# A change to a kernel

A Trainium2 kernel in Tile for eight cores. Each change is traced through the code before it is run; then its result is given, and at the end why.

## The inputs

From the reference program:

~~~python
D_MODEL = 1024
BATCH = 1
SEQ = 256
DEPTH = 2
D_MIX = 2 * D_MODEL
D_SSD = D_MIX // 2
SSD_HEAD_DIM = 64
SSD_HEADS = D_SSD // SSD_HEAD_DIM
SSD_GROUPS = 2
SSD_HEADS_PER_GROUP = SSD_HEADS // SSD_GROUPS
SSD_STATE = 128
SSD_CHUNK = 128
CONV_WIDTH = 4
D_CONV = D_SSD + 2 * SSD_GROUPS * SSD_STATE
D_SGU = D_MIX - D_SSD
SGU_HEAD_DIM = 128
SGU_HEADS = D_SGU // SGU_HEAD_DIM
SGU_CHUNK = 128
D_IN_PROJ = D_SSD + D_CONV + SSD_HEADS + 2 * D_SGU
D_FF = 3584
N_EXPERTS = 8
TOP_K = 2
N_DENSE = (DEPTH + 1) // 2
N_MOE = DEPTH // 2
EPS = 1e-6
kernel_name = 'hymba_style_ssd_gmlp_moe_trunk'
_drawn_inputs = setup_float32
def setup_float32(seed: int = 0) -> dict:
    key = jax.random.key(0)
    ks = jax.random.split(key, 24)
    f32 = jnp.float32
    def nrm(k, shape, scale):
        return jax.random.normal(k, shape, f32) * scale
    def gain(k, shape):
        return 1.0 + 0.02 * jax.random.normal(k, shape, f32)
    dt0 = jnp.exp(jax.random.uniform(ks[5], (DEPTH, SSD_HEADS), f32, np.log(1e-3), np.log(1e-1)))
    dt_bias = dt0 + jnp.log(-jnp.expm1(-dt0))
    a_log = jnp.log(jax.random.uniform(ks[6], (DEPTH, SSD_HEADS), f32, 1.0, 16.0))
    return {
        'x': jax.random.normal(ks[0], (BATCH, SEQ, D_MODEL), f32),
        'norm_mix_g': gain(ks[1], (DEPTH, D_MODEL)),
        'w_in': nrm(ks[2], (DEPTH, D_MODEL, D_IN_PROJ), D_MODEL ** -0.5),
        'conv_w': nrm(ks[3], (DEPTH, CONV_WIDTH, D_CONV), CONV_WIDTH ** -0.5),
        'conv_b': nrm(ks[4], (DEPTH, D_CONV), 0.02),
        'dt_bias': dt_bias,
        'a_log': a_log,
        'd_skip': gain(ks[7], (DEPTH, SSD_HEADS)),
        'ssd_norm_g': gain(ks[8], (DEPTH, D_SSD)),
        'sgu_norm_g': gain(ks[9], (DEPTH, D_SGU)),
        'sgu_norm_b': nrm(ks[10], (DEPTH, D_SGU), 0.02),
        'w_spatial': nrm(ks[11], (DEPTH, SGU_HEADS, SGU_CHUNK, SGU_CHUNK), SGU_CHUNK ** -0.5),
        'b_spatial': gain(ks[12], (DEPTH, SGU_HEADS, SGU_CHUNK)),
        'sgu_out_g': gain(ks[13], (DEPTH, D_SGU)),
        'w_out': nrm(ks[14], (DEPTH, D_MIX, D_MODEL), D_MIX ** -0.5),
        'norm_ffn_g': gain(ks[15], (DEPTH, D_MODEL)),
        'ffn_w_gate': nrm(ks[16], (N_DENSE, D_MODEL, D_FF), D_MODEL ** -0.5),
        'ffn_w_up': nrm(ks[17], (N_DENSE, D_MODEL, D_FF), D_MODEL ** -0.5),
        'ffn_w_down': nrm(ks[18], (N_DENSE, D_FF, D_MODEL), D_FF ** -0.5),
        'moe_w_router': nrm(ks[19], (N_MOE, D_MODEL, N_EXPERTS), D_MODEL ** -0.5),
        'moe_w_gate': nrm(ks[20], (N_MOE, N_EXPERTS, D_MODEL, D_FF), D_MODEL ** -0.5),
        'moe_w_up': nrm(ks[21], (N_MOE, N_EXPERTS, D_MODEL, D_FF), D_MODEL ** -0.5),
        'moe_w_down': nrm(ks[22], (N_MOE, N_EXPERTS, D_FF, D_MODEL), D_FF ** -0.5),
        'final_norm_g': gain(ks[23], (D_MODEL,)),
    }
def setup_float32(seed=0):
    import zlib
    import numpy as np
    out = dict(_drawn_inputs(seed))
    spreads = {}
    factors = {'d_skip': 2.914, 'sgu_norm_g': 4.143, 'sgu_norm_b': 2.927, 'final_norm_g': 2.905}
    for name, (base, spread) in spreads.items():
        noise = np.random.default_rng([zlib.crc32(name.encode()), seed]).standard_normal(out[name].shape)
        drawn = base * np.exp(spread * noise) if base else spread * noise
        out[name] = __import__('jax').numpy.asarray(drawn.astype(out[name].dtype))
    for name, factor in factors.items():
        out[name] = (out[name] * factor).astype(out[name].dtype)
    return out
def setup_inputs():
    return {k: jnp.asarray(v).astype(jnp.bfloat16) for k, v in setup_float32(0).items()}
~~~

## The kernel

This version passes the check below. Parts that the changes do not touch are left out, as marked.

~~~python
from concourse import mybir
import concourse.bass as bass
from concourse.masks import make_identity
AX = ("core_a", "core_b", "hbm")
G = [list(range(8))]
bf = mybir.dt.bfloat16
f32 = mybir.dt.float32
i32 = mybir.dt.int32
ALU = mybir.AluOpType
ACT = mybir.ActivationFunctionType
X = mybir.AxisListType.X
EPS = 1e-6
# ... lines 13 to 18 left out
        "w_spatial": (None, AX, None, None), "b_spatial": (None, AX, None),
        "ffn_w_gate": (None, None, AX), "ffn_w_up": (None, None, AX), "ffn_w_down": (None, AX, None),
        "moe_w_router": (None, AX, None),
        "moe_w_gate": (None, None, None, AX), "moe_w_up": (None, None, None, AX),
        "moe_w_down": (None, None, AX, None),
        "final_norm_g": (AX,),
    }
def kernel(tc, ins, outs):
    nc = tc.nc
    V, S, PE, PL = nc.vector, nc.scalar, nc.tensor, nc.gpsimd
    out = outs[0]
    with (
        tc.sbuf_pool(name="const", bufs=1) as cp,
        tc.sbuf_pool(name="wp", bufs=1) as wp,
        tc.sbuf_pool(name="wk", bufs=1) as wk,
        tc.sbuf_pool(name="sm", bufs=2) as sm,
    ):
        pid = nc.sync.partition_id()
        pida = nc.scalar.partition_id()
        SYNC = mybir.DependencyInfo(mybir.DependencyClass.Sync, mybir.DependencyReason.DATA)
        hist = []
        def wload(o, i):
            d = nc.sync.dma_start(out=o, in_=i)
            if len(hist) >= DEPTH_DMA:
# ... lines 43 to 50 stand in the diff
        S.dma_start(out=prow[0:8], in_=ins["norm_mix_g"][0].rearrange("(k p) -> k p", p=128))
        gof = (pida // 4) * 128
        cw = ins["conv_w"].rearrange("l k c -> (l k) c")
        cb_ = ins["conv_b"]
        S.dma_start(out=xs[:], in_=ins["x"][0].rearrange("(c p) d -> p c d", p=128)[:, :, bass.ds(pida * 128, 128)])
        S.dma_start(out=prow[8:16], in_=cw[:, bass.ds(pida * 128, 128)])
        S.dma_start(out=prow[16:24], in_=cw[:, bass.ds(gof + 1024, 128)])
        S.dma_start(out=prow[24:32], in_=cw[:, bass.ds(gof + 1280, 128)])
        S.dma_start(out=prow[32:34], in_=cb_[:, bass.ds(pida * 128, 128)])
        S.dma_start(out=prow[34:36], in_=cb_[:, bass.ds(gof + 1024, 128)])
        S.dma_start(out=prow[36:38], in_=cb_[:, bass.ds(gof + 1280, 128)])
        S.dma_start(out=prow[48:49], in_=ins["norm_mix_g"][1:2, bass.ds(pida * 128, 128)])
        for r, n in ((38, "ssd_norm_g"), (40, "sgu_norm_g"), (42, "sgu_norm_b"), (44, "sgu_out_g"), (46, "norm_ffn_g")):
            PL.dma_start(out=prow[r:r + 2], in_=ins[n][:, :])
        PL.dma_start(out=prow[49:50], in_=ins["final_norm_g"].rearrange("(a b) -> a b", a=1))
        bcs = cp.tile([128, 12], bf, name="bcs")
        for i, n in enumerate(("dt_bias", "a_log", "d_skip")):
            PL.dma_start(out=bcs[:, 4 * i:4 * i + 4], in_=ins[n].rearrange("a b -> (a b)").partition_broadcast(128))
        bsB = cp.tile([128, 2, 128], bf, name="bsB")
        PL.dma_start(out=bsB[:], in_=ins["b_spatial"].rearrange("l h i -> (l h i)").partition_broadcast(128).rearrange("p (l i) -> p l i", l=2))
        wsr = cp.tile([128, 2, 128], bf, name="wsr")
# ... lines 72 to 78 stand in the diff
            wi = ins["w_in"][l].rearrange("(k p) f -> p k f", p=128)
            for dst, n, off in ((640, 128, pid * 128 + 3600), (768, 2, pid * 2 + 2560), (0, 128, pid * 128 + 1024),
                                (128, 128, goff + 2048), (256, 128, goff + 2304),
                                (384, 128, pid * 128), (512, 128, pid * 128 + 2576)):
                wload(w[:, :, dst:dst + n], wi[:, :, bass.ds(off, n)])
            win.append(w)
        def load_wout(l):
            w = wp.tile([128, 2, 1024], bf, name=f"wout{l}", tag="wout", bufs=2)
            for i in range(2):
# ... lines 88 to 103 stand in the diff
        load_ff(ins["ffn_w_gate"][0], ins["ffn_w_up"][0], ins["ffn_w_down"][0])
        load_mixer(1)
        load_wout(1)
        for e in range(8):
            load_ff(ins["moe_w_gate"][0, e], ins["moe_w_up"][0, e], ins["moe_w_down"][0, e])
        idb = cp.tile([128, 128], bf, name="idb")
        make_identity(nc, idb[:])
        idf = cp.tile([128, 128], f32, name="idf")
        make_identity(nc, idf[:])
        LT = cp.tile([128, 128], f32, name="LT")
        PL.memset(LT[:], 1.0)
        PL.affine_select(LT[:], LT[:], [[1, 128]], ALU.is_ge, 0.0, base=0, channel_multiplier=-1)
        MN = cp.tile([128, 128], f32, name="MN")
        PL.memset(MN[:], 0.0)
# ... lines 118 to 123 stand in the diff
            sh = sm.tile([128, n], i32, name="rsi")
            V.tensor_scalar(sh[:], v[:].bitcast(i32), 1, None, op0=ALU.logical_shift_right)
            y = sm.tile([128, n], f32, name="rsy", bufs=4)
            V.tensor_scalar(y[:].bitcast(i32), sh[:], -1, 0x5F3759DF, op0=ALU.mult, op1=ALU.add)
            a = sm.tile([128, n], f32, name="rsa")
            for _ in range(2):
                V.tensor_mul(a[:], y[:], y[:])
                V.scalar_tensor_tensor(a[:], a[:], -0.5, v[:], op0=ALU.mult, op1=ALU.mult)
                V.scalar_tensor_tensor(y[:], a[:], 1.5, y[:], op0=ALU.add, op1=ALU.mult)
            return y
        def allgather(dst, src):
            with tc.collective(replica_groups=G, shared_outs=[dst[:]], sems=1) as cc:
                (r,) = cc.sems
                s_ = src if isinstance(src, bass.AP) else src[:]
                cc.remote_dma_broadcast_einops(dst[:], s_, remote_sem=r, repeat="R p f -> S p R f")
                cc.wait_inc(r, 16, acquire=[dst[:]])
        def alltoall(dst, src):
            with tc.collective(replica_groups=G, shared_outs=[dst[:]], sems=1) as cc:
                (r,) = cc.sems
                cc.remote_dma_broadcast_einops(dst[:], src[:], remote_sem=r, rearrange="R p S f -> S p R f")
                cc.wait_inc(r, 16, acquire=[dst[:]])
        pp_cm = tc.psum_pool(name="pp", bufs=8)
        pp = pp_cm.__enter__()
        def bank(dt=f32, n=512):
            return pp.tile([128, n], dt, name="ps", tag="ps")
        pb = bank(bf, 1024)
        PE.transpose(pb[:, 0:64], prow[:], idb[0:64, 0:64])
        pc = cp.tile([128, 64], f32, name="pc")
        V.tensor_copy(pc[:], pb[:, 0:64])
        pch = cp.tile([128, 64], f32, name="pch")
        V.tensor_scalar_mul(pch[:], pc[:], 0.5)
        bcf = cp.tile([128, 12], f32, name="bcf")
        V.tensor_copy(bcf[:], bcs[:])
        S.activation(bcf[:, 4:8], bcs[:, 4:8], ACT.Exp)
        V.tensor_scalar_mul(bcf[:, 4:8], bcf[:, 4:8], -1.0)
        dcol = cp.tile([128, 2], f32, name="dcol")
        dsr = bcf[:, 8:12].rearrange("p (l h) -> p h l", h=2)
        V.tensor_scalar_mul(dcol[0:64], dsr[0:64, 0], 0.5)
        V.tensor_scalar_mul(dcol[64:128], dsr[64:128, 1], 0.5)
        wsT = cp.tile([128, 2, 128], bf, name="wsT")
        R = cp.tile([128, 2, 128], f32, name="R")
        pw = bank(bf, 1024)
        for l in range(2):
            PE.transpose(pw[:, l * 128:l * 128 + 128], wsr[:, l], idb[:])
            V.tensor_mul(wsT[:, l], pw[:, l * 128:l * 128 + 128], LT[:])
        pr = bank()
        for l in range(2):
            PE.matmul(pr[:, l * 128:l * 128 + 128], lhsT=oneb[:, 0:128], rhs=wsT[:, l], start=True, stop=True)
            V.scalar_tensor_tensor(R[:, l], pr[:, l * 128:l * 128 + 128], pc[:, 42 + l:43 + l], bsB[:, l], op0=ALU.mult, op1=ALU.add)
        dg = cp.tile([128, 24, 128], bf, name="dg")
        for j in range(24):
            PL.tensor_scalar_mul(dg[:, j], idb[:], pc[:, 8 + j:9 + j])
        cbr = cp.tile([1, 6, 128], bf, name="cbr")
        nc.gpsimd.dma_start(out=cbr[:], in_=prow[32:38, :])
        hres = wk.tile([128, 256], f32, name="hres0", tag="hres", bufs=2)
        px = bank(bf, 1024)
# ... lines 180 to 186 stand in the diff
                for c in range(2):
                    PE.transpose(px[:, kk * 256 + c * 128:kk * 256 + c * 128 + 128], xt[:, c, (2 * k2 + kk) * 128:(2 * k2 + kk + 1) * 128], idb[:])
            for kk in range(2):
                k = 2 * k2 + kk
# ... lines 191 to 197 stand in the diff
            p = bank()
            for j in range(n):
                PE.matmul(p[:, j * 128:j * 128 + 128], lhsT=cols[:, j:j + 1].to_broadcast([128, 128]), rhs=idf[:], start=True, stop=True)
            return p
        def mixer(l, hT, rs):
            w = win[l]
            T = lambda shape, dt, name, bufs=1: wk.tile(shape, dt, name=name, bufs=bufs)
            pv = bank()
            for c in range(2):
                for k in range(8):
                    PE.matmul(pv[:, c * 256:c * 256 + 130], lhsT=hT[:, k, c * 128:c * 128 + 128], rhs=w[:, k, 640:770], start=k == 0, stop=k == 7)
            pT = {}
            rB = None
            for nm, off in (("x", 0), ("B", 128), ("C", 256), ("z", 384), ("u", 512)):
                p = bank()
                for k in range(8):
                    PE.matmul(p[:, 0:256], lhsT=w[:, k, off:off + 128], rhs=hT[:, k, 0:256], start=k == 0, stop=k == 7)
                pT[nm] = p
                if rB is None:
                    rp = rows(rs, 2)
                    rB = T([128, 256], f32, "rB")
                    V.tensor_copy(rB[:], rp[:, 0:256])
            vg = T([128, 2, 128], f32, "vg")
            vst = T([128, 4], f32, "vst")
            for c in range(2):
                S.activation(vg[:, c], pv[:, c * 256:c * 256 + 128], ACT.Gelu, scale=rs[:, c:c + 1], accum_out=vst[:, 2 * c:2 * c + 1])
                jk = sm.tile([128, 128], f32, name="jk")
                V.tensor_tensor_reduce(jk[:], vg[:, c], vg[:, c], 1.0, 0.0, op0=ALU.mult, op1=ALU.add, accum_out=vst[:, 2 * c + 1:2 * c + 2])
# ... lines 226 to 230 left out
            for i, nm in enumerate(("x", "B", "C")):
                V.tensor_mul(xp[:, i, 3:259], pT[nm][:, 0:256], rB[:])
                p = bank()
                for k in range(4):
                    PE.matmul(p[:, 0:256], lhsT=dg[:, i * 8 + l * 4 + k], rhs=xp[:, i, k:k + 256], start=k == 0, stop=False)
                PE.matmul(p[:, 0:256], lhsT=cbr[0:1, 2 * i + l], rhs=oneb[0:1, 0:256], start=False, stop=True)
                th = sm.tile([128, 256], f32, name="th",bufs=1)
                S.activation(th[:], p[:, 0:256], ACT.Tanh, scale=0.5)
                V.scalar_tensor_tensor(xc[:, i], th[:], 1.0, p[:, 0:256], op0=ALU.add, op1=ALU.mult)
            zs = T([128, 256], f32, "zs")
            V.tensor_mul(zs[:], pT["z"][:, 0:256], rB[:])
            th = sm.tile([128, 256], f32, name="th",bufs=1)
            S.activation(th[:], zs[:], ACT.Tanh, scale=0.5)
            V.scalar_tensor_tensor(zs[:], th[:], 1.0, zs[:], op0=ALU.add, op1=ALU.mult)
            us = T([128, 256], f32, "us")
            V.tensor_mul(us[:], pT["u"][:, 0:256], rB[:])
            S.activation(us[:], us[:], ACT.Gelu)
            dtp = T([128, 4], f32, "dtp")
            for c in range(2):
                V.scalar_tensor_tensor(dtp[:, 2 * c:2 * c + 2], pv[:, c * 256 + 128:c * 256 + 130], rs[:, c:c + 1], bcf[:, 2 * l:2 * l + 2], op0=ALU.mult, op1=ALU.add)
            ab = sm.tile([128, 4], f32, name="ab")
            V.scalar_tensor_tensor(ab[:], dtp[:], -1.0, dtp[:], op0=ALU.mult, op1=ALU.max)
            S.activation(ab[:], ab[:], ACT.Exp, scale=-1.0)
            S.activation(ab[:], ab[:], ACT.Ln, bias=1.0)
            V.scalar_tensor_tensor(dtp[:], dtp[:], 0.0, ab[:], op0=ALU.max, op1=ALU.add)
            da = T([128, 4], f32, "da")
            V.tensor_tensor(da[:].rearrange("p (c h) -> p c h", c=2), dtp[:].rearrange("p (c h) -> p c h", c=2), bcf[:, 4 + 2 * l:6 + 2 * l].unsqueeze(1).to_broadcast([128, 2, 2]), op=ALU.mult)
            pcs = bank()
            for j in range(4):
                PE.matmul(pcs[:, j * 128:j * 128 + 128], lhsT=da[:, j:j + 1].to_broadcast([128, 128]), rhs=LT[:], start=True, stop=True)
            pcc = bank()
            PE.matmul(pcc[:, 0:4], lhsT=LT[:], rhs=da[:], start=True, stop=True)
# ... lines 263 to 279 left out
            for c in range(2):
                PE.transpose(ptr[:, c * 128:c * 128 + 128], xc[:, 0, c * 128:c * 128 + 128], idb[:])
            PE.transpose(ptr[:, 256:384], xc[:, 1, 0:128], idb[:])
# ... lines 283 to 289 left out
            S.activation(btk[:], ptr[:, 256:384], ACT.Copy, scale=0.5)
            pcb = bank()
            for c in range(2):
                PE.matmul(pcb[:, c * 128:c * 128 + 128], lhsT=xc[:, 1, c * 128:c * 128 + 128], rhs=xc[:, 2, c * 128:c * 128 + 128], start=True, stop=True)
            sc = T([128, 4, 128], bf, "sc")
            for c in range(2):
                for h in range(2):
                    V.scalar_tensor_tensor(sc[:, 2 * c + h], pcb[:, c * 128:c * 128 + 128], 0.25, DT[:, 2 * c + h], op0=ALU.mult, op1=ALU.mult)
            pst = bank()
            PE.matmul(pst[:, 0:128], lhsT=btk[:], rhs=xde[:], start=True, stop=True)
# ... lines 300 to 302 left out
            for h in range(2):
                V.scalar_tensor_tensor(ce[:, h], xc[:, 2, 128:256], 0.5, ecs[:, h], op0=ALU.mult, op1=ALU.mult)
            py = bank()
            for h in range(2):
                o = py[h * 64:h * 64 + 64]
                PE.matmul(o[:, 0:128], lhsT=xdt[:, 0, h * 64:h * 64 + 64], rhs=sc[:, h], start=True, stop=True)
                PE.matmul(o[:, 128:256], lhsT=xdt[:, 1, h * 64:h * 64 + 64], rhs=sc[:, 2 + h], start=True, stop=False)
                PE.matmul(o[:, 128:256], lhsT=st[:, h * 64:h * 64 + 64], rhs=ce[:, h], start=False, stop=True)
            y = T([128, 2, 256], f32, "y")
            V.scalar_tensor_tensor(y[:, 0], xc[:, 0], dcol[:, l:l + 1], py[:, 0:256], op0=ALU.mult, op1=ALU.add)
            V.tensor_mul(y[:, 0], y[:, 0], zs[:])
            vs = T([128, 4], f32, "vs")
            V.tensor_reduce(vs[:], vsa[:].rearrange("p r s -> p s r"), axis=X, op=ALU.add)
# ... lines 316 to 320 left out
            V.scalar_tensor_tensor(va[:], vs2[:, 1], 1.0 / 1024, va[:], op0=ALU.mult, op1=ALU.subtract)
            V.tensor_scalar_max(va[:], va[:], 0.0)
            rv = rsqrt(va[:], 1.0, 2)
            vn = T([128, 2, 128], bf, "vn")
            pg = bank()
            for c in range(2):
                V.tensor_scalar(vn[:, c], vg[:, c], mu[:, c:c + 1], rv[:, c:c + 1], op0=ALU.subtract, op1=ALU.mult)
                PE.matmul(pg[:, c * 128:c * 128 + 128], lhsT=vn[:, c], rhs=wsT[:, l], start=True, stop=True)
            gt = T([128, 256], f32, "gt")
            V.scalar_tensor_tensor(gt[:].rearrange("p (c i) -> p c i", c=2), pg[:, 0:256].rearrange("p (c i) -> p c i", c=2), pc[:, 40 + l:41 + l], R[:, l].unsqueeze(1).to_broadcast([128, 2, 128]), op0=ALU.mult, op1=ALU.add)
            V.tensor_mul(y[:, 1], gt[:], us[:])
            sq = T([128, 2, 256], bf, "sq")
            pss = bank()
            for i in range(2):
                S.activation(sq[:, i], y[:, i], ACT.Square)
                for c in range(2):
                    PE.matmul(pss[:, 2 * i + c:2 * i + c + 1], lhsT=sq[:, i, c * 128:c * 128 + 128], rhs=oneb[:, 0:1], start=True, stop=True)
            yst = T([128, 4], f32, "yst")
            V.tensor_copy(yst[:, 2:4], pss[:, 2:4])
            V.tensor_scalar_mul(yst[:, 0:2], pss[:, 0:2], 0.25)
            ysa = T([128, 8, 4], f32, "ysa")
            allgather(ysa, yst)
            yss = T([128, 4], f32, "yss")
            V.tensor_reduce(yss[:], ysa[:].rearrange("p r s -> p s r"), axis=X, op=ALU.add)
            ry = rsqrt(yss[:], 1.0 / 1024, 4)
            rp = rows(ry, 4)
# ... lines 347 to 353 stand in the diff
                for mm in range(2):
                    m = 2 * m2 + mm
                    for i in range(2):
                        PE.matmul(p[:, mm * 256:mm * 256 + 256], lhsT=wo[:, i, m * 128:m * 128 + 128], rhs=yn[:, i], start=i == 0, stop=i == 1)
                dst = part[:, 2 * m2:2 * m2 + 2].rearrange("p a b -> p (a b)")
                if m2 % 2:
                    S.copy(dst, p[:])
                else:
                    V.tensor_copy(dst, p[:])
            return part
        def reduce_and_share(part, hres, gcol, name):
            z = wk.tile([128, 8, 256], bf, name="z", bufs=1)
            alltoall(z, part)
            p = bank()
            for r in range(8):
                PE.matmul(p[:, 0:256], lhsT=idb[:], rhs=z[:, r], start=r == 0, stop=r == 7)
            hn = wk.tile([128, 256], f32, name="hn" + name, tag="hres", bufs=2)
            V.tensor_add(hn[:], p[:, 0:256], hres[:])
            pay = wk.tile([128, 260], bf, name="pay", bufs=2)
            V.tensor_scalar_mul(pay[:, 0:256], hn[:], gcol)
            sq = wk.tile([128, 256], bf, name="hsq")
            S.activation(sq[:], hn[:], ACT.Square)
            ps = bank()
# ... lines 377 to 383 stand in the diff
            V.tensor_reduce(ss[:], hT[:, :, 256:260].bitcast(f32).rearrange("p r s -> p s r"), axis=X, op=ALU.add)
            return hn, hT, rsqrt(ss[:], 1.0 / 1024, 2)
        def ffn_up(g, hT, rB, act, scale=None):
            for m in range(4):
                pgu = bank()
                for j in range(2):
                    for k in range(8):
                        PE.matmul(pgu[0:112, j * 256:j * 256 + 256], lhsT=g[:, k, j * 448 + m * 112:j * 448 + m * 112 + 112], rhs=hT[:, k, 0:256], start=k == 0, stop=k == 7)
                gs = wk.tile([112, 256], f32, name="gs", bufs=2)
                V.tensor_mul(gs[:], pgu[0:112, 0:256], rB[0:112])
                sl = wk.tile([112, 256], f32, name="sl", bufs=2)
                S.activation(sl[:], gs[:], ACT.Silu)
                V.tensor_mul(sl[:], sl[:], (rB if scale is None else scale)[0:112])
                V.tensor_mul(act[:, m], pgu[0:112, 256:512], sl[:])
        part = mixer(0, hT, rs)
        hres, hT, rs = reduce_and_share(part, hres, pc[:, 46:47], "a")
        rp = rows(rs, 2)
        rB = wk.tile([128, 256], f32, name="rBf")
# ... lines 402 to 414 stand in the diff
            else:
                V.tensor_copy(dst, p[:])
        hres, hT, rs = reduce_and_share(part, hres, pc[:, 48:49], "b")
# ... lines 418 to 523 stand in the diff
~~~

## The check

Each version is built for the chip and then run in the instruction-level simulator with its race detector on. The run must end, and the outputs must be finite and agree with the reference within bounds. A version can fail by a data race, a semaphore race, a deadlock, NaN or inf, wrong values, a read of memory that it has not written, or a refusal by the build. The simulator fills memory that was never written with NaN and refuses most reads of bytes that still belong to an earlier tile. Tile gives a tile its slot at its first write; tiles of one tag take their slots in the order in which the code first writes them, while other ready work may be reordered; a deadlock over slots is found when the kernel is built.

## Change 1, to the kernel above

~~~diff
--- before.py
+++ after.py
@@ -43,8 +43,8 @@
                 tc.add_manual_dep(d.ins, hist[-DEPTH_DMA].ins.name, SYNC, reason="throttle")
             hist.append(d)
             return d
-        xt = wk.tile([128, 2, 1024], bf, name="xt")
-        wload(xt[:], ins["x"][0].rearrange("(c p) d -> p c d", p=128))
+        xt = wk.tile([128, 8, 256], bf, name="xt", tag="part", bufs=1)[:].rearrange("p (c a) b -> p c (a b)", c=2)
+        wload(xt, ins["x"][0].rearrange("(c p) d -> p c d", p=128))
         xs = wk.tile([128, 2, 128], bf, name="xs")
         prow = cp.tile([64, 128], bf, name="prow")
         V.memset(prow[:], 0.0)
@@ -72,7 +72,7 @@
         PL.dma_start(out=wsr[:], in_=ins["w_spatial"].rearrange("l h i j -> i (l h) j"))
         wrt = cp.tile([128, 8], bf, name="wrt")
         PL.dma_start(out=wrt[:], in_=ins["moe_w_router"][0])
-        win, wout, gu, dn = [], [], [], []
+        win, wout, gu, guf, dn = [], [], [], [], []
         goff = (pid // 4) * 128
         def load_mixer(l):
             w = wp.tile([128, 8, 770], bf, name=f"win{l}", tag="win", bufs=2)
@@ -88,16 +88,24 @@
                 wload(w[:, i, :], ins["w_out"][l][bass.ds(pid * 128 + 1024 * i, 128), :])
             wout.append(w)
         def load_ff(g_, u_, d_):
-            t = wp.tile([128, 8, 896], bf, name=f"gu{len(gu)}", tag="gu", bufs=4)
+            tf = wp.tile([128, 7232], bf, name=f"gu{len(gu)}", tag="gu", bufs=4)
+            t = tf[:, 0:7168].rearrange("p (k f) -> p k f", k=8)
             for h, src in ((0, g_), (448, u_)):
                 r = src.rearrange("(k p) f -> p k f", p=128)
                 for kk in (0, 4):
                     wload(t[:, kk:kk + 4, h:h + 448], r[:, kk:kk + 4, :])
+            PL.memset(tf[:, 7168:7232], 0.0)
             gu.append(t)
-            t = wp.tile([112, 4, 1024], bf, name=f"dn{len(dn)}", tag="dn", bufs=3)
-            r = d_.rearrange("(k p) f -> p k f", p=112)
-            for kk in (0, 2):
-                wload(t[:, kk:kk + 2], r[:, kk:kk + 2])
+            guf.append(tf)
+            t = wp.tile([128, 4, 1024], bf, name=f"dn{len(dn)}", tag="dn", bufs=3)
+            if len(dn) == 0:
+                r = d_.rearrange("(k p) f -> p k f", p=112)
+                for kk in (0, 2):
+                    wload(t[0:112, kk:kk + 2], r[:, kk:kk + 2])
+            else:
+                wload(t[:, 0:3], d_[0:384, :].rearrange("(k p) f -> p k f", p=128))
+                PL.memset(t[64:128, 3], 0.0)
+                wload(t[0:64, 3], d_[384:448, :])
             dn.append(t)
         load_mixer(0)
         load_wout(0)
@@ -118,6 +126,13 @@
         PL.affine_select(MN[:], MN[:], [[1, 128]], ALU.is_ge, -1e30, base=0, channel_multiplier=-1)
         oneb = cp.tile([128, 256], bf, name="oneb")
         V.memset(oneb[:], 1.0)
+        ltb = cp.tile([128, 128], bf, name="ltb")
+        PL.memset(ltb[:], 1.0)
+        PL.affine_select(ltb[:], ltb[:], [[1, 128]], ALU.is_gt, 0.0, base=0, channel_multiplier=-1)
+        iota9 = cp.tile([128, 9], f32, name="iota9")
+        PL.iota(iota9[:], [[1, 9]], base=0, channel_multiplier=0, allow_small_or_imprecise_dtypes=True)
+        iot = cp.tile([128, 512], mybir.dt.float16, name="iot")
+        PL.iota(iot[:], [[1, 512]], base=0, channel_multiplier=0, allow_small_or_imprecise_dtypes=True)
         def rsqrt(src, scale, n, eps=EPS):
             v = sm.tile([128, n], f32, name="rsv")
             V.tensor_scalar(v[:], src, scale, eps, op0=ALU.mult, op1=ALU.add)
@@ -180,7 +195,7 @@
         for c in range(2):
             PE.transpose(px[:, c * 128:c * 128 + 128], xs[:, c], idb[:])
         V.tensor_copy(hres[:], px[:, 0:256])
-        hT = wk.tile([128, 8, 256], bf, name="hT0")
+        hT = wk.tile([128, 8, 146], f32, name="hT0", tag="hT", bufs=2)[:].rearrange("p a b -> p (a b)")[:, 0:1024].bitcast(bf).rearrange("p (k t) -> p k t", k=8)
         for k2 in range(4):
             px = bank(bf, 1024)
             for kk in range(2):
@@ -191,7 +206,7 @@
                 V.tensor_scalar_mul(hT[:, k], px[:, kk * 256:kk * 256 + 256], pc[:, k:k + 1])
         ss0 = sm.tile([128, 2], f32, name="ss0")
         for c in range(2):
-            junk = wk.tile([128, 1024], bf, name="junk", bufs=2)
+            junk = wk.tile([128, 1024], bf, name="junk", bufs=1)
             S.activation(junk[:], xt[:, c], ACT.Square, accum_out=ss0[:, c:c + 1])
         rs = rsqrt(ss0[:], 1.0 / 1024, 2)
         def rows(cols, n, dt=f32):
@@ -347,7 +362,7 @@
             yn = T([128, 2, 256], bf, "yn")
             V.scalar_tensor_tensor(yn[:, 0], y[:, 0], pch[:, 38 + l:39 + l], rp[:, 0:256], op0=ALU.mult, op1=ALU.mult)
             V.scalar_tensor_tensor(yn[:, 1], y[:, 1], pc[:, 44 + l:45 + l], rp[:, 256:512], op0=ALU.mult, op1=ALU.mult)
-            part = wk.tile([128, 8, 256], bf, name=f"part", bufs=1)
+            part = wk.tile([128, 8, 256], bf, name="part", tag="part", bufs=1)
             wo = wout[l]
             for m2 in range(4):
                 p = bank()
@@ -377,7 +392,7 @@
             for c in range(2):
                 PE.matmul(ps[:, c:c + 1], lhsT=sq[:, c * 128:c * 128 + 128], rhs=oneb[:, 0:1], start=True, stop=True)
             V.tensor_copy(pay[:, 256:260].bitcast(f32), ps[:, 0:2])
-            hTf = wk.tile([128, 8, 130], f32, name="hTg", bufs=1)
+            hTf = wk.tile([128, 1168], f32, name="hTg", tag="hT", bufs=2)[:, 0:1040].rearrange("p (r f) -> p r f", r=8)
             allgather(hTf, pay[:].bitcast(f32))
             hT = hTf[:].bitcast(bf)
             ss = sm.tile([128, 2], f32, name="hss")
@@ -402,13 +417,13 @@
         V.tensor_copy(rB[:], rp[:, 0:256])
         act = wk.tile([112, 4, 256], bf, name="act", bufs=2)
         ffn_up(gu[0], hT, rB, act)
-        part = wk.tile([128, 8, 256], bf, name="part", bufs=1)
+        part = wk.tile([128, 8, 256], bf, name="part", tag="part", bufs=1)
         for m2 in range(4):
             p = bank()
             for mm in range(2):
                 m = 2 * m2 + mm
                 for k in range(4):
-                    PE.matmul(p[:, mm * 256:mm * 256 + 256], lhsT=dn[0][:, k, m * 128:m * 128 + 128], rhs=act[:, k], start=k == 0, stop=k == 3)
+                    PE.matmul(p[:, mm * 256:mm * 256 + 256], lhsT=dn[0][0:112, k, m * 128:m * 128 + 128], rhs=act[:, k], start=k == 0, stop=k == 3)
             dst = part[:, 2 * m2:2 * m2 + 2].rearrange("p a b -> p (a b)")
             if m2 % 2:
                 S.copy(dst, p[:])
@@ -418,106 +433,182 @@
         part = mixer(1, hT, rs)
         z = wk.tile([128, 8, 256], bf, name="z", bufs=1)
         alltoall(z, part)
-        p = bank()
-        for r in range(8):
-            PE.matmul(p[:, 0:256], lhsT=idb[:], rhs=z[:, r], start=r == 0, stop=r == 7)
-        h3 = wk.tile([128, 256], f32, name="h3")
-        V.tensor_add(h3[:], p[:, 0:256], hres[:])
-        hg = wk.tile([128, 256], f32, name="hg")
-        V.tensor_scalar_mul(hg[:], h3[:], pc[:, 47:48])
-        sq = wk.tile([128, 256], bf, name="hsq")
-        S.activation(sq[:], h3[:], ACT.Square)
-        wrf = cp.tile([128, 8], f32, name="wrf")
-        V.tensor_copy(wrf[:], wrt[:])
+        wrg = cp.tile([128, 8], f32, name="wrg")
+        V.tensor_scalar_mul(wrg[:], wrt[:], pc[:, 47:48])
+        RB = cp.tile([128, 144], bf, name="RB")
+        V.tensor_copy(RB[:, 0:128], idb[:])
+        V.tensor_copy(RB[:, 128:136], wrg[:])
+        V.tensor_sub(RB[:, 136:144], wrg[:], RB[:, 128:136])
+        RF = cp.tile([128, 144], f32, name="RF")
+        V.memset(RF[:], 0.0)
+        V.tensor_copy(RF[:, 0:128], idf[:])
+        V.tensor_copy(RF[:, 128:136], wrg[:])
+        gffr = bank()
+        PE.matmul(gffr[:, 0:128], lhsT=pc[:, 47:48].to_broadcast([128, 128]), rhs=idf[:], start=True, stop=True)
+        PE.matmul(gffr[:, 128:256], lhsT=pc[:, 49:50].to_broadcast([128, 128]), rhs=idf[:], start=True, stop=True)
+        gB = cp.tile([128, 2, 128], f32, name="gBr")
+        V.tensor_copy(gB[:].rearrange("p a b -> p (a b)"), gffr[:, 0:256])
+        h3t = wk.tile([128, 2, 128], f32, name="h3t")
         pay = wk.tile([128, 292], bf, name="pay3")
-        V.tensor_copy(pay[:, 0:256], hg[:])
-        ps = bank()
-        for c in range(2):
-            PE.matmul(ps[:, c * 9 + 8:c * 9 + 9], lhsT=sq[:, c * 128:c * 128 + 128], rhs=oneb[:, 0:1], start=True, stop=True)
-            PE.matmul(ps[:, c * 9:c * 9 + 8], lhsT=hg[:, c * 128:c * 128 + 128], rhs=wrf[:], start=True, stop=True)
-        V.tensor_copy(pay[:, 256:292].bitcast(f32), ps[:, 0:18])
-        hTf = wk.tile([128, 8, 146], f32, name="hTm")
+        stt = wk.tile([128, 2, 9], f32, name="stt")
+        for c in range(2):
+            p = bank()
+            PE.matmul(p[:, 0:144], lhsT=hres[:, c * 128:c * 128 + 128], rhs=RF[:], start=True, stop=False)
+            for r in range(8):
+                PE.matmul(p[:, 0:144], lhsT=z[:, r, c * 128:c * 128 + 128], rhs=RB[:], start=False, stop=r == 7)
+            V.tensor_mul(pay[:, c * 128:c * 128 + 128], p[:, 0:128], gB[:, 0])
+            jk = sm.tile([128, 128], f32, name="jk")
+            S.activation(jk[:], p[:, 0:128], ACT.Square, accum_out=stt[:, c, 8:9])
+            S.copy(stt[:, c, 0:8], p[:, 128:136])
+            V.tensor_add(stt[:, c, 0:8], stt[:, c, 0:8], p[:, 136:144])
+            S.copy(h3t[:, c], p[:, 0:128])
+        V.tensor_copy(pay[:, 256:292].bitcast(f32), stt[:].rearrange("p c s -> p (c s)"))
+        hTf = wk.tile([128, 8, 146], f32, name="hTm", tag="hT", bufs=2)
         allgather(hTf, pay[:].bitcast(f32))
-        hT = hTf[:].bitcast(bf)
+        hk = hTf[:].bitcast(bf)
         lg = wk.tile([128, 2, 9], f32, name="lg")
-        V.tensor_reduce(lg[:].rearrange("p c s -> p (c s)"), hT[:, :, 256:292].bitcast(f32).rearrange("p r s -> p s r"), axis=X, op=ALU.add)
+        V.tensor_reduce(lg[:].rearrange("p c s -> p (c s)"), hk[:, :, 256:292].bitcast(f32).rearrange("p r s -> p s r"), axis=X, op=ALU.add)
+        mx = wk.tile([128, 2, 8], f32, name="mx")
+        mi = wk.tile([128, 2, 8], mybir.dt.uint32, name="mi")
+        for c in range(2):
+            V.max(mx[:, c], lg[:, c, 0:8])
+            V.max_index(mi[:, c], mx[:, c], lg[:, c, 0:8])
+        mif = wk.tile([128, 2, 2], f32, name="mif")
+        V.tensor_copy(mif[:], mi[:, :, 0:2])
+        io = iota9[:].unsqueeze(1).unsqueeze(1).to_broadcast([128, 2, 2, 9])
+        mb_ = mif[:].unsqueeze(3).to_broadcast([128, 2, 2, 9])
+        OH = wk.tile([128, 2, 2, 9], bf, name="OH")
+        GT = wk.tile([128, 2, 2, 9], bf, name="GT")
+        V.tensor_tensor(OH[:], io, mb_, op=ALU.is_equal)
+        V.tensor_tensor(GT[:], io, mb_, op=ALU.is_gt)
+        pos = bank()
+        for c in range(3):
+            o = pos[:, c * 9:c * 9 + 9]
+            seq = [(oneb[:, 0:128], GT[:, a, b]) for a in range(2) for b in range(2)]
+            if c < 2:
+                seq += [(ltb[:], OH[:, c, b]) for b in range(2)]
+            if c == 1:
+                seq += [(oneb[:, 0:128], OH[:, 0, b]) for b in range(2)]
+            for q, (a, b) in enumerate(seq):
+                PE.matmul(o, lhsT=a, rhs=b, start=q == 0, stop=q == len(seq) - 1)
+        offf = wk.tile([128, 9], f32, name="offf")
+        V.tensor_copy(offf[:], pos[:, 18:27])
+        offi = wk.tile([128, 9], i32, name="offi")
+        V.tensor_copy(offi[:], pos[:, 18:27])
+        ncf = wk.tile([128, 8], f32, name="ncf")
+        V.tensor_sub(ncf[:], offf[:, 1:9], offf[:, 0:8])
+        nci = wk.tile([128, 8], i32, name="nci")
+        V.tensor_scalar_max(nci[:], ncf[:], 1.0)
+        pr_ = wk.tile([128, 2, 2, 9], f32, name="pr_")
+        V.tensor_tensor(pr_[:], OH[:], pos[:, 0:18].rearrange("p (c e) -> p c e", c=2).unsqueeze(2).to_broadcast([128, 2, 2, 9]), op=ALU.mult)
+        sl4 = wk.tile([128, 2, 2], f32, name="sl4")
+        V.tensor_reduce(sl4[:], pr_[:], axis=X, op=ALU.add)
+        OB = wk.tile([128, 2, 512], bf, name="OB")
+        o2 = wk.tile([128, 2, 512], bf, name="o2")
+        for c in range(2):
+            V.tensor_scalar(o2[:, c], iot[:], sl4[:, c, 1:2], None, op0=ALU.is_equal)
+            V.scalar_tensor_tensor(OB[:, c], iot[:], sl4[:, c, 0:1], o2[:, c], op0=ALU.is_equal, op1=ALU.add)
         rs = rsqrt(lg[:, :, 8], 1.0 / 1024, 2)
-        gates = wk.tile([128, 2, 8], f32, name="gates")
-        iota8 = cp.tile([128, 8], f32, name="iota8")
-        PL.iota(iota8[:], [[1, 8]], base=0, channel_multiplier=0, allow_small_or_imprecise_dtypes=True)
-        for c in range(2):
-            lgs = sm.tile([128, 8], f32, name="lgs")
-            V.tensor_scalar_mul(lgs[:], lg[:, c, 0:8], rs[:, c:c + 1])
-            mx = sm.tile([128, 8], f32, name="mx")
-            mi = sm.tile([128, 8], mybir.dt.uint32, name="mi")
-            V.max(mx[:], lgs[:])
-            V.max_index(mi[:], mx[:], lgs[:])
-            mif = sm.tile([128, 8], f32, name="mif")
-            V.tensor_copy(mif[:], mi[:])
-            w2 = sm.tile([128, 2], f32, name="w2")
-            V.tensor_sub(w2[:, 0:1], mx[:, 0:1], mx[:, 1:2])
-            S.activation(w2[:, 0:1], w2[:, 0:1], ACT.Sigmoid)
-            V.tensor_scalar(w2[:, 1:2], w2[:, 0:1], -1.0, 1.0, op0=ALU.mult, op1=ALU.add)
-            oh = sm.tile([128, 8], f32, name="oh")
-            V.tensor_scalar(oh[:], iota8[:], mif[:, 1:2], w2[:, 1:2], op0=ALU.is_equal, op1=ALU.mult)
-            V.tensor_scalar(gates[:, c], iota8[:], mif[:, 0:1], w2[:, 0:1], op0=ALU.is_equal, op1=ALU.mult)
-            V.tensor_add(gates[:, c], gates[:, c], oh[:])
-            V.tensor_scalar_mul(gates[:, c], gates[:, c], rs[:, c:c + 1])
-        rp = rows(rs, 2)
-        rB = wk.tile([128, 256], f32, name="rBf")
-        V.tensor_copy(rB[:], rp[:, 0:256])
+        htn = wk.tile([128, 8, 146], f32, name="htn", tag="hT", bufs=2)[:].rearrange("p a b -> p (a b)")[:, 0:1024].bitcast(bf).rearrange("p (c k t) -> p c k t", c=2, k=8)
+        V.tensor_scalar_mul(htn[:, 0], hk[:, :, 0:128], rs[:, 0:1])
+        S.activation(htn[:, 1], hk[:, :, 128:256], ACT.Copy, scale=rs[:, 1:2])
+        XT = wp.tile([128, 8, 770], bf, name="XT", tag="win", bufs=2)
+        PL.memset(XT[:, :, 512:768], 0.0)
+        for k in range(8):
+            p = bank()
+            for c in range(2):
+                PE.matmul(p[:], lhsT=htn[:, c, k], rhs=OB[:, c], start=c == 0, stop=c == 1)
+            if k % 2:
+                S.copy(XT[:, k, 0:512], p[:])
+            else:
+                V.tensor_copy(XT[:, k, 0:512], p[:])
+        dl = wk.tile([128, 2], f32, name="dl")
+        V.tensor_sub(dl[:], mx[:, :, 0], mx[:, :, 1])
+        V.tensor_mul(dl[:], dl[:], rs[:])
+        w2 = wk.tile([128, 2, 2], f32, name="w2")
+        for j in range(2):
+            S.activation(w2[:, :, j], dl[:], ACT.Sigmoid, scale=1.0 if j == 0 else -1.0)
+        GS = wk.tile([128, 4, 256], bf, name="GS")
+        for c in range(2):
+            V.tensor_scalar(OB[:, c], iot[:], sl4[:, c, 0:1], w2[:, c, 0:1], op0=ALU.is_equal, op1=ALU.mult)
+            V.scalar_tensor_tensor(OB[:, c], o2[:, c], w2[:, c, 1:2], OB[:, c], op0=ALU.mult, op1=ALU.add)
+        for b in range(4):
+            p = bank(bf, 1024)
+            for c in range(2):
+                PE.transpose(p[:, c * 128:c * 128 + 128], OB[:, c, b * 128:b * 128 + 128], idb[:])
+            V.tensor_copy(GS[:, b], p[:, 0:256])
+        nregs, offr = [], []
+        for e in range(8):
+            nv = nc.values_load(nci[0:1, e:e + 1], engines=[mybir.EngineType.PE], min_val=1, max_val=256)
+            sr = PE.shape_register(e)
+            PE.move_shape([sr], [[(1, nv)]])
+            nregs.append(sr)
+            offr.append(nc.values_load(offi[0:1, e:e + 1], engines=[mybir.EngineType.DVE, mybir.EngineType.Activation], min_val=0, max_val=512))
+        zo = wp.tile([128, 8, 770], bf, name="zo", tag="win", bufs=2)
+        for e in range(8):
+            g, d = guf[1 + e], dn[1 + e]
+            xe = wp.tile([128, 2, 1024], bf, name="xe", tag="wout", bufs=2)[:].rearrange("p a (b c) -> p (a b) c", b=4)
+            V.tensor_copy(xe, XT[:, :, bass.ds(offr[e], 256)])
+            act = wk.tile([128, 4, 256], bf, name="act", bufs=2)
+            for h in range(2):
+                pgt, put = bank(), bank()
+                for ps, c0 in ((pgt, 0), (put, 448)):
+                    for m in range(2):
+                        f = 2 * h + m
+                        for k in range(8):
+                            PE.matmul(ps[:, m * 256:m * 256 + 256].shape_from_register(nregs[e]), lhsT=g[:, k * 896 + c0 + f * 128:k * 896 + c0 + f * 128 + 128],
+                                      rhs=xe[:, k].shape_from_register(nregs[e]), start=k == 0, stop=k == 7)
+                sl = wk.tile([128, 512], f32, name="slm", bufs=2)
+                S.activation(sl[:], pgt[:], ACT.Silu)
+                V.tensor_mul(act[:, 2 * h:2 * h + 2].rearrange("p a b -> p (a b)"), put[:], sl[:])
+            for m2 in range(4):
+                p = bank()
+                for mm in range(2):
+                    m = 2 * m2 + mm
+                    for k in range(4):
+                        PE.matmul(p[:, mm * 256:mm * 256 + 256].shape_from_register(nregs[e]), lhsT=d[:, k, m * 128:m * 128 + 128],
+                                  rhs=act[:, k].shape_from_register(nregs[e]), start=k == 0, stop=k == 3)
+                dst = zo[:, 2 * m2:2 * m2 + 2, bass.ds(offr[e], 256)]
+                src = p[:].rearrange("p (a b) -> p a b", a=2)
+                if m2 % 2:
+                    S.copy(dst, src)
+                else:
+                    V.tensor_copy(dst, src)
+        zr = wk.tile([128, 8, 512], bf, name="zr")
+        with tc.collective(replica_groups=G, shared_outs=[zr[:]], sems=1) as cc:
+            (r,) = cc.sems
+            cc.remote_dma_broadcast_einops(zr[:], zo[:, :, 0:512], remote_sem=r, rearrange="R p S f -> S p R f")
+            cc.wait_inc(r, 16, acquire=[zr[:]])
+        py = bank()
+        for b in range(4):
+            for r in range(8):
+                PE.matmul(py[:, b * 128:b * 128 + 128], lhsT=zr[:, r, b * 128:b * 128 + 128], rhs=idb[:], start=r == 0, stop=r == 7)
+        yb = wk.tile([128, 512], bf, name="yb")
+        V.tensor_copy(yb[:], py[:])
+        pay = wk.tile([128, 2, 130], bf, name="pay4")
+        h4 = wk.tile([128, 2, 128], f32, name="h4")
+        st4 = wk.tile([128, 2], f32, name="st4")
+        for c in range(2):
+            p = bank()
+            for b in range(4):
+                PE.matmul(p[:, 0:128], lhsT=GS[:, b, c * 128:c * 128 + 128], rhs=yb[:, b * 128:b * 128 + 128], start=b == 0, stop=b == 3)
+            V.tensor_add(h4[:, c], p[:, 0:128], h3t[:, c])
+            jk = sm.tile([128, 128], f32, name="jk")
+            S.activation(jk[:], h4[:, c], ACT.Square, accum_out=st4[:, c:c + 1])
+            V.tensor_mul(pay[:, c, 0:128], h4[:, c], gB[:, 1])
+        V.tensor_copy(pay[:, :, 128:130].bitcast(f32), st4[:].unsqueeze(2))
+        fin = wk.tile([128, 1168], f32, name="fin", tag="hT", bufs=2)[:, 0:1040].rearrange("p (r f) -> p r f", r=8)
+        with tc.collective(replica_groups=G, shared_outs=[fin[:]], sems=1) as cc:
+            (r,) = cc.sems
+            cc.remote_dma_broadcast_einops(fin[:], pay[:].bitcast(f32).rearrange("p c f -> p (c f)"), remote_sem=r, repeat="R p f -> S p R f")
+            cc.wait_inc(r, 16, acquire=[fin[:]])
+        f4 = fin[:].bitcast(bf).rearrange("p r (c f) -> p r c f", c=2)
+        ss = sm.tile([128, 2], f32, name="hss")
+        for c in range(2):
+            V.tensor_reduce(ss[:, c:c + 1], f4[:, :, c, 128:130].bitcast(f32).rearrange("p r s -> p (r s)"), axis=X, op=ALU.add)
+        rs = rsqrt(ss[:], 1.0 / 1024, 2)
+        o = wk.tile([128, 8, 146], f32, name="o", tag="hT", bufs=2)[:].rearrange("p a b -> p (a b)")[:, 0:1024].bitcast(bf).rearrange("p (c t) -> p c t", c=2)
+        for c in range(2):
+            V.tensor_scalar_mul(o[:, c].rearrange("p (r f) -> p r f", r=8), f4[:, :, c, 0:128], rs[:, c:c + 1])
+            nc.sync.dma_start(out=out[0, c * 128:c * 128 + 128, :], in_=o[:, c])
         pp_cm.__exit__(None, None, None)
-        with tc.psum_pool(name="pa", bufs=1) as pa, tc.psum_pool(name="pq", bufs=3) as pq:
-            pp = pq
-            acc = [pa.tile([128, 512], f32, name=f"acc{i}") for i in range(4)]
-            for e in range(8):
-                rp = pq.tile([128, 512], f32, name="ps", tag="ps")
-                for c in range(2):
-                    PE.matmul(rp[:, c * 128:c * 128 + 128], lhsT=gates[:, c, e:e + 1].to_broadcast([128, 128]), rhs=idf[:], start=True, stop=True)
-                gB = wk.tile([128, 256], f32, name="gB", bufs=2)
-                V.tensor_copy(gB[:], rp[:, 0:256])
-                act = wk.tile([112, 4, 256], bf, name="act", bufs=2)
-                ffn_up(gu[1 + e], hT, rB, act, gB)
-                d = dn[1 + e]
-                for m in range(8):
-                    for k in range(4):
-                        PE.matmul(acc[m // 2][:, (m % 2) * 256:(m % 2) * 256 + 256], lhsT=d[:, k, m * 128:m * 128 + 128], rhs=act[:, k],
-                                  start=e == 0 and k == 0 and m % 2 == 0, stop=e == 7 and k == 3 and m % 2 == 1, skip_group_check=True)
-            part = wk.tile([128, 8, 256], bf, name="part", bufs=1)
-            for m2 in range(4):
-                dst = part[:, 2 * m2:2 * m2 + 2].rearrange("p a b -> p (a b)")
-                if m2 % 2:
-                    S.copy(dst, acc[m2][:])
-                else:
-                    V.tensor_copy(dst, acc[m2][:])
-            z = wk.tile([128, 8, 256], bf, name="z", bufs=1)
-            alltoall(z, part)
-            p = pq.tile([128, 512], f32, name="ps", tag="ps")
-            for r in range(8):
-                PE.matmul(p[:, 0:256], lhsT=idb[:], rhs=z[:, r], start=r == 0, stop=r == 7)
-            h4 = wk.tile([128, 256], f32, name="h4")
-            V.tensor_add(h4[:], p[:, 0:256], h3[:])
-            sq = wk.tile([128, 256], bf, name="hsq")
-            S.activation(sq[:], h4[:], ACT.Square)
-            V.tensor_scalar_mul(h4[:], h4[:], pc[:, 49:50])
-            pay = wk.tile([128, 2, 130], bf, name="pay4")
-            pt = pq.tile([128, 512], f32, name="ps", tag="ps")
-            for c in range(2):
-                PE.transpose(pt[:, c * 128:c * 128 + 128], h4[:, c * 128:c * 128 + 128], idf[:])
-                PE.matmul(pt[:, 256 + c:257 + c], lhsT=sq[:, c * 128:c * 128 + 128], rhs=oneb[:, 0:1], start=True, stop=True)
-            V.tensor_copy(pay[:, :, 0:128], pt[:, 0:256].rearrange("p (c f) -> p c f", c=2))
-            V.tensor_copy(pay[:, :, 128:130].bitcast(f32), pt[:, 256:258].unsqueeze(2))
-            fin = wk.tile([128, 8, 130], f32, name="fin")
-            with tc.collective(replica_groups=G, shared_outs=[fin[:]], sems=1) as cc:
-                (r,) = cc.sems
-                cc.remote_dma_broadcast_einops(fin[:], pay[:].bitcast(f32).rearrange("p c f -> p (c f)"), remote_sem=r, repeat="R p f -> S p R f")
-                cc.wait_inc(r, 16, acquire=[fin[:]])
-            f4 = fin[:].bitcast(bf).rearrange("p r (c f) -> p r c f", c=2)
-            ss = sm.tile([128, 2], f32, name="hss")
-            for c in range(2):
-                V.tensor_reduce(ss[:, c:c + 1], f4[:, :, c, 128:130].bitcast(f32).rearrange("p r s -> p (r s)"), axis=X, op=ALU.add)
-            rs = rsqrt(ss[:], 1.0 / 1024, 2)
-            o = wk.tile([128, 2, 1024], bf, name="o")
-            for c in range(2):
-                V.tensor_scalar_mul(o[:, c].rearrange("p (r f) -> p r f", r=8), f4[:, :, c, 0:128], rs[:, c:c + 1])
-                nc.sync.dma_start(out=out[0, c * 128:c * 128 + 128, :], in_=o[:, c])
~~~

### Trace

1. Hunks in order.
 - `xt` moves to tag `part` (bufs=1) as a rearranged view.
 - `guf` list added.
 - `load_ff`: gate/up tile becomes `[128, 7232]` with a zeroed tail. `dn` becomes 128 partitions, MoE rows in blocks of 128, 128, 128, 64, with a zeroed half block.
 - Constants `ltb`, `iota9`, `iot` added.
 - `hT0`, `hTg`, `hTm`, `htn`, `fin`, `o` share tag `hT` (bufs=2). `junk` has one buffer.
 - Dense down projection slices `dn[0][0:112]`.
 - MoE is rewritten: router in token layout, sorted slots, `XT`/`zo` in tag `win`, `xe` in tag `wout`, matmuls whose column count comes from a shape register, an all-to-all of 512 slots, a combine through `GS`, and the final gather.

2. Tag `part`: `xt` is first written by the x load and last read by the transposes and the `junk` activations. `part` of mixer 0 is written much later and depends on those results. Tile releases `xt` after all its readers. The slot closes.

3. Tag `hT`, two slots of 8*146*4 = 4672 B (1168*4 is the same). Order: `hT0` slot 0, gather "a" slot 1, gather "b" slot 0, `hTm` slot 1, `htn` slot 0, `fin` slot 1, `o` slot 0. "b" needs `hT0` finished (mixer 0); `hTm` needs "a" finished (dense FFN); `htn` needs "b" finished (mixer 1) and reads `hTm`, in the other slot; `fin` follows the last read of `hTm`; `o` reads `fin` and replaces `htn`. No tile needs its own slot's successor, so no cycle.

4. Weight tails. The highest lhsT column is k=7, c0=448, f=3: 7*896+448+384 = 7104, ending at 7232, exactly the tile width; `PL.memset(tf[:, 7168:7232], 0.0)` covers the tail. The gate block f=3 takes columns 384..511, so its partitions 64..127 are up columns; the up block f=3 runs into the next k. Both are finite, and `PL.memset(t[64:128, 3], 0.0)` kills them in the down product. The down rows are 384+64 = 448, the core's shard of 3584. Correct.

5. Could the new Pool memsets deadlock? The memset for `gu4` needs `gu0` released, and the identities come later in the code on the same engine. Tile may place other ready work first, and the identities depend on nothing in `gu`. The slot order inside `gu` and `dn` remains 0, 1, 2 and so on. No cycle follows.

6. Router. For c the bank gets `hres` against `RF` with start, then eight `z` products against `RB`, stop at r=7. Columns 0..127 give token-major h3; 128..135 and 136..143 give the high and low router parts, added through SBUF, so VectorE takes one PSUM input there. `pay` takes p and SBUF `gB`, which is also legal. `gB[:, 0]` holds the column-47 gain along the free dimension. The gathered `hk[:, r, c*128:...]` then has tokens on partitions. Correct.

7. Slots. `GT` summed over tokens gives, for e, the assignments with index below e: offset of e, 512 at e=8. `ltb` is 1 where j > p, so lhsT gives an exclusive prefix; c=1 adds the c=0 counts. `sl4` picks offset plus rank, a permutation of 0..511. fp16 represents 0..511 exactly. The three groups in `pos` use disjoint columns and run one after another, so a later start clears bits only of finished groups.

8. Dispatch. `XT[:, k, 0:512]` is htn^T times one-hot; 512..767 are zeroed. `bass.ds(offr[e], 256)` with offset up to 512 ends at 768 of 770. Every byte read into `xe` was written under `XT`.

9. Expert loop, e=0. `nregs[0]` holds the count of expert 0. The eight counts sum to 512, so the mean is 64. All eight cannot be 256; at most two can, because 256*8 is 2048. The gate matmuls write `ps[:, m * 256:m * 256 + 256].shape_from_register(nregs[e])`. With a count of 64 the bank holds columns 0..63 and 256..319 after m=0 and m=1. Columns 64..255 and 320..511 are not written by any instruction for this `pgt`.

10. Next reader: `S.activation(sl[:], pgt[:], ACT.Silu)`. It takes all 512 columns with no shape register. Then `V.tensor_mul(act[...], put[:], sl[:])` takes all 512 of `put`. Does an earlier instruction give those columns contents under the new names? `pgt, put = bank(), bank()` are new tiles of tag `ps`, and nothing memsets them. Their bytes belong to whichever tile had the slot before, such as a transpose bank or an `XT` bank. The Trainium skill (PSUM page) says that a start matmul clears only the written bits over the bank and that bytes the matmul does not write keep their old data. So the columns hold another tile's data.

11. Is the leftover harmless in value? `act` columns past the count are not consumed, because the down matmul's rhs also carries `nregs[e]`. The down bank is again copied whole, through `src = p[:].rearrange(...)`, to 256 columns of `zo` from `offr[e]`. For e=1, columns from offset 1 overwrite the tail of e=0; for a middle expert the same; for e=7 the tail falls beyond 512, which the exchange omits with `zo[:, :, 0:512]`. A zero count writes one column, overwritten by the next expert or lying at or past 512. Final values would come out right. The check nonetheless refuses the read itself. `XT`'s zeroed tail covers this for SBUF; no counterpart exists for `pgt`, `put` or `p`.

12. Remaining places. On `zo`, odd m2 is always ScalarE and even always VectorE, on disjoint rows. `zr` has 8*512 columns, matching the exchange. `py` groups are sequential per b. `GS` puts slots on partitions and `yb` does too, so the combine contracts slots. `h4`, `pay`, `fin` keep the earlier 130-column layout. The SBUF total cannot be formed, since mixer lines are left out; savings and additions nearly balance. How the builder bounds registers for `values_load` is not shown.

13. Weighing. Slots, indexing, routing arithmetic and value flow all close. The fault is the full-width reads of `pgt`, `put` and the down `p`: with counts summing to 512 over eight experts, at least six are below 256, on any schedule. Values alone would survive, so the expected first failure is a refused read of bytes of an earlier tile. The remaining doubt is whether a register-shaped write is recorded at its full 256-column extent, in which case the version would pass.

Verdict before the run: it reads memory that it has not written, or goes out of bounds (chance of passing: 38 in 100).

### Result

The version read memory that it had not written, or went out of bounds.

~~~text
concourse.bass_interp.WorkerFailure: Worker process crashed during simulation: 1 (exit code 1), 2 (exit code 1), 3 (exit code 1), 4 (exit code 1), 5 (exit code 1), 6 (exit code 1), 7 (exit code 1), 8 (exit code 1)
Worker 1 raised RuntimeError: Attempt to read data for psum tensor ps_1576 (id: 84) accessed memory that's potentially conflicting with
- ps_1337 (line 163, id: 76)
(The other workers' errors are in this exception's `raised`, and on stderr.)
~~~

## Trying a fix

Steps 9 to 11 found this. `ps_1576` is one of the loop's `ps` banks, read whole after register-shaped matmuls; `ps_1337` is the earlier tile whose bytes remain, and line 163 is its own. A full-width first write is needed for `pgt`, `put` and the down `p`.

~~~diff
--- before.py
+++ after.py
@@ -554,4 +554,5 @@
                 pgt, put = bank(), bank()
                 for ps, c0 in ((pgt, 0), (put, 448)):
+                    V.memset(ps[:], 0.0)
                     for m in range(2):
                         f = 2 * h + m
@@ -564,4 +565,5 @@
             for m2 in range(4):
                 p = bank()
+                V.memset(p[:], 0.0)
                 for mm in range(2):
                     m = 2 * m2 + mm
~~~

Each memset writes all 512 fp32 columns of its bank, so the later full-width reads find the tile's own bytes. The start matmuls clear bits, not data, and overwrite the live columns. No space is added, and slots are still first written in code order. What remains is a fault hidden behind this one, in the register-offset writes to `zo`, the exchange or the combine, and whether dependencies cover the register-shaped writes. Chance of passing: 77 in 100.

The patched version passed the check.

The run confirms that the memsets in the two patched loops remove the refused read and that slots, routing and values then pass; it was not run on a chip. Line 163 of the changed file is the `return pp.tile(...)` in `bank`, which every `ps` bank shares, so that line does not tell the tiles apart; that `ps_1576` is a bank of the expert loop follows from the code and from the pass of the patch. The patch meets the check's rule, since each bank is written whole under its own name. It only quiets the check: it puts zeros in columns that the value flow discards anyway, and the live columns are as before. It adds eight VectorE memsets per expert, and a bank's matmuls now wait for its memset. Neither hunk was tested alone.

## Why change 1 failed

The deciding rule is the check's own: most reads of bytes that still belong to an earlier tile are refused, and a new tile takes over only what is written under its name. Before the change, `ffn_up` wrote both fixed 256-column halves on the partitions that it read, so its reads were covered.

A chip would not be harmed (not run): the Trainium skill's PSUM page says unwritten bytes keep old data, and the value flow discards them.

The trace in hindsight. The forecast was right. Steps 9 and 10 decided it: partial register-sized writes, then a whole-bank read of a fresh tile.

False step: step 12, "`h4`, `pay`, `fin` keep the earlier 130-column layout"; `h4` is `[128, 2, 128]`, without 130 columns.

"savings and additions nearly balance" in step 12 is a guess, never added up. Step 9's reason "because 256*8 is 2048" does not give its "at most two can"; that bound holds because two counts of 256 already make 512.

The result settles step 13's doubt: a register-shaped write does not count as covering the full 256 columns. Since the workers crashed during simulation, it also settles that the kernel was built: no slot deadlock (steps 3 and 5), no space refusal, no refusal of the `values_load` bounds. The patched version puts zeros in the leftover columns, so its pass bears out the routing and slot arithmetic, but does not test step 11's claim that another tile's data there would be harmless.

To carry over. When matmuls take their column count from a register, compare each later read of that tile with the columns actually written under its name; every column that is read must have been written first, by one write or by several, or the read must be narrowed to the written columns.
